# A change to a kernel

A Trainium2 kernel in raw Bass. Each change is traced through the code before it is run; then its result is given, and at the end why.

## The inputs

From the reference program:

~~~python
D_MODEL = 1024
BATCH = 1
SEQ = 256
DEPTH = 1
N_MEM = 256
SB_HEADS = 8
SB_HEAD_DIM = 64
SB_WIDTH = SB_HEADS * SB_HEAD_DIM
ML_HEADS = 4
ML_HEAD_DIM = 128
ML_WIDTH = ML_HEADS * ML_HEAD_DIM
ML_CONV = 4
ML_CHUNK = 128
XA_HEADS = 4
XA_HEAD_DIM = 128
XA_WIDTH = XA_HEADS * XA_HEAD_DIM
N_BRANCH = 3
D_FF = 2816
FF_CONV = 3
Q_BLOCK = 128
EPS = 1e-6
IN_SIZES = (SB_WIDTH, SB_WIDTH, SB_WIDTH, ML_WIDTH, ML_WIDTH, ML_WIDTH, ML_WIDTH,
            ML_HEADS, ML_HEADS, XA_WIDTH, N_BRANCH * D_MODEL)
IN_TOTAL = sum(IN_SIZES)
DEPTH_2 = 2
MEM_LEN = 256
HG_HEADS = 8
HG_KDIM = 128
HG_VDIM = 128
HG_QK_W = HG_HEADS * HG_KDIM
HG_WIDTH = HG_HEADS * HG_VDIM
HG_CHUNK = 64
MLA_HEADS = 8
MLA_NOPE = 64
MLA_ROPE = 32
MLA_VDIM = 64
MLA_WIDTH = MLA_HEADS * MLA_VDIM
MLA_Q_RANK = 256
MLA_KV_RANK = 128
ROPE_THETA = 10000.0
MEM_HEADS = 4
MEM_HDIM = 128
MEM_WIDTH = MEM_HEADS * MEM_HDIM
MIX_WIDTH = HG_WIDTH + MLA_WIDTH + MEM_WIDTH
IN_WIDTH = sum(IN_SIZES_2)
RMS_EPS = 1e-6
def setup_inputs(seed=0):
    out = dict(first_inputs(seed))
    for name, value in second_inputs(seed + 1).items():
        if name != "x":
            out[name + "_2"] = value
    return out
def setup_inputs(seed=0):
    import zlib
    import numpy as np
    out = dict(_drawn_inputs(seed))
    spreads = {}
    factors = {'g_mix': 3.499,
     'ml_conv_b': 8.0,
     'ml_b_i': 64.0,
     'ml_g_out': 8.0,
     'g_mem': 8.0,
     'xa_g_q': 8.0,
     'xa_g_k': 8.0,
     'g_ffn': 3.784,
     'ff_conv_b': 7.596,
     'mem_2': 6.149,
     'hgrn_lb_logits_2': 4.042,
     'hgrn_out_norm_2': 8.0,
     'mla_q_norm_2': 8.0,
     'mla_kv_norm_2': 8.0,
     'w_mla_uq_2': 4.52,
     'w_mla_uk_2': 5.019,
     'w_mla_uv_2': 2.892,
     'w_mem_k_2': 6.875,
     'w_mem_v_2': 5.94}
    for name, (base, spread) in spreads.items():
        noise = np.random.default_rng([zlib.crc32(name.encode()), seed]).standard_normal(out[name].shape)
        drawn = base * np.exp(spread * noise) if base else spread * noise
        out[name] = __import__('jax').numpy.asarray(drawn.astype(out[name].dtype))
    for name, factor in factors.items():
        out[name] = (out[name] * factor).astype(out[name].dtype)
    return out
~~~

## The kernel

This version passes the check below. Parts that the changes do not touch are left out, as marked.

~~~python
import contextlib
import math
import numpy as np
import concourse.bass as bass
from concourse import mybir
F32 = mybir.dt.float32
F32R = mybir.dt.float32r
U32 = mybir.dt.uint32
I32 = mybir.dt.int32
ALU = mybir.AluOpType
ACT = mybir.ActivationFunctionType
AX = mybir.AxisListType
P = 128
SEQ, DM = 256, 1024
NB = SEQ // P
KT = DM // P
EPS, LN_EPS, NEG = 1e-6, 1e-5, -1e30
LAYERS = 2
ALPHA = (2 * LAYERS) ** 0.25
SB_H, SB_D = 8, 64
ML_H, ML_D = 4, 128
XA_H, XA_D = 4, 128
D_FF = 2816
FT = D_FF // P
# ... lines 25 to 29 left out
HALVES = (64, 32, 16, 8, 4, 2, 1)
SMALL = HALVES[2:]
def constants():
# ... lines 33 to 60 left out
    tree = np.zeros((P, NB, 1 + len(HALVES), P), np.float32)
# ... lines 62 to 68 left out
    table = np.concatenate([np.asarray(a, np.float32) for a in parts.values()], 1)
    return np.ascontiguousarray(table), at, np.ascontiguousarray(tree.reshape(P, -1))
# ... lines 71 to 76 stand in the diff
    return loads[0][1], sum(n for _, _, n, _ in loads)
# ... lines 78 to 130 left out
FEATURE_MAJOR = ("if", "sbq", "sbk", "mlq", "mlk", "up", "memk", "memq", "memg", "mlag", "hgf", "hgq", "hgg")
N1, N2 = 38, 24
SLOTS = 4
SPLIT = 6
class Signals:
# ... lines 136 to 144 stand in the diff
        self.mem_in = new("mem_in")
        self.mem2_in = new("mem2_in")
        self.rows_in = new("rows_in")
# ... lines 148 to 150 left out
        self.w_lo = new("w_lo")
        self.w_used = new("w_used")
# ... lines 153 to 165 stand in the diff
        self.tok_half = new("tok_half")
        self.ln_x = new("ln_x")
        self.norm_r = new("norm_r")
        self.norm_x = new("norm_x")
        self.tr_done = new("tr_done")
        self.tr_hi = new("tr_hi")
        self.xa_ss = new("xa_ss")
        self.xa_r = new("xa_r")
        self.xa_n = new("xa_n")
# ... lines 175 to 260 left out
        self.ln_r = new("ln_r")
# ... lines 262 to 270 stand in the diff
    for L in range(LAYERS):
# ... lines 272 to 285 left out
        for to, b, e in runs:
# ... lines 287 to 295 left out
    with ctx:
        def sb(name, dims, dt=F32):
            return ctx.enter_context(nc.sbuf_tensor(name, dims, dt))
# ... lines 299 to 304 left out
        y_lo = sb("y_lo", [P, FT, SEQ], F32R)
# ... lines 306 to 317 stand in the diff
        epsb = sb("epsb", [P, 2])
        posi = sb("posi", [P, NB], I32)
        turns = sb("turns", [P, NB * ROPE // 2], I32)
        arena = sb("arena", [P, 16384])
        proj = [ctx.enter_context(nc.psum_tensor(f"proj{i}", [P, NB, 512], F32)) for i in range(2)]
        mix = ctx.enter_context(nc.psum_tensor("mix", [P, 4, 512], F32))
# ... lines 324 to 329 stand in the diff
        level = cst("level").bitcast(U32).rearrange("p (l t) -> p l t", t=32)
        def ar(at, *dims):
            v = arena[:, at:at + math.prod(dims)]
            if len(dims) == 2:
                return v.rearrange("p (a b) -> p a b", b=dims[1])
# ... lines 335 to 340 stand in the diff
            return v.unsqueeze(1).to_broadcast([v.shape[0], n, *v.shape[1:]])
        def f32(v):
            return v.bitcast(F32)
        s = Signals(lambda name: ctx.enter_context(nc.semaphore(name)))
        w_loaded = [ctx.enter_context(nc.semaphore(f"w_loaded{i}")) for i in range(SLOTS)]
# ... lines 346 to 348 left out
            def link(ins):
                count[0] += 1
                ins.then_inc(sem, 1)
                eng.wait_ge(sem, count[0])
# ... lines 353 to 355 left out
        def out_of(name, L):
            g = place[L, name]
            return evac[g % 2], g // 2 + 1
        def bank(name, L=None):
            return proj[place[L, name] % 2][:, :, :]
        def tiles(name, L=None):
            return bank(name, L).rearrange("p b (j t) -> p (b j) t", t=SEQ)
        def stage(n, L):
            return s.mixed, n if L is None else STAGES1 + STAGES2 * L + n
        def pieces_until(name, L):
# ... lines 366 to 372 stand in the diff
        SBQK, SBV = ar(9216, 8, SEQ), ar(11264, NB, 512)
# ... lines 374 to 380 left out
        ROWS = [ar(8208 + 256 * n, SEQ) for n in range(4)]
# ... lines 382 to 388 stand in the diff
        LQ, LK = ar(1024, NB, MLA_H, QK_D), ar(2560, NB, MLA_H, QK_D)
# ... lines 390 to 402 left out
        LF_hi = y_hi[:, 0:8, :].rearrange("p k t -> p (k t)").rearrange("p (b d) -> p b d", b=NB)
# ... lines 404 to 410 stand in the diff
            half = P if l == 0 else HALVES[l - 1]
            heads = slice(u // 2 * 2, u // 2 * 2 + 2)
# ... lines 413 to 419 left out
            return bass.AP(tensor=v.tensor, offset=v.offset, ap=[v.ap[0], [TRI, 2], [b_step, 2], [1, n]])
# ... lines 421 to 431 stand in the diff
                k, n = dims[c]
                view = raw[c % SLOTS][:, 0:k * n].rearrange("p (k c) -> p k c", c=n)
                for src, _, cols, shift in loads:
                    sp.dma_start(view[:, :, shift:shift + cols], src).then_inc(w_loaded[c % SLOTS], 16)
            sp.wait_ge(s.ln_x, 4 * LAYERS - 2)
            sp.dma_start(out[0, 0:P], X[:, 0, :]).then_inc(s.out_done, 16)
            for c in range(2):
                cols = slice(c * 512, (c + 1) * 512)
                sp.wait_ge(s.ln_x, 4 * LAYERS - 1 + c)
                sp.dma_start(out[0, P:SEQ, cols], X[:, 1, cols]).then_inc(s.out_done, 16)
# ... lines 442 to 460 stand in the diff
                pool.wait_ge(s.hg_z, 8 * L + 1)
                nc.gpsimd.memset(arena[:, 0:3584], 0.0).then_inc(s.hg_zero, 1)
                pool.wait_ge(s.hg_o, 4 * L + 4)
                pool.dma_start(LNG[:, :], a["ln_g_2"][L:L + 1, :].to_broadcast([P, DM])).then_inc(s.ln_in, 16)
                pool.dma_start(LNB[:, :], a["ln_b_2"][L:L + 1, :].to_broadcast([P, DM])).then_inc(s.ln_in, 16)
        @block.tensor
        def _(pe):
            mm = nc.tensor.matmul
            def project(name, L, hi, lo, tile0=0, ready=None, part=None, half=None):
# ... lines 470 to 477 left out
                for n in range(begin_at, end_at):
# ... lines 479 to 487 left out
                    if name.rstrip("0123456789") in FEATURE_MAJOR:
                        rows = min(cols, P)
                        for j in range(cols // rows):
                            o = o_feature[0:rows, j, :]
                            for i in range(k):
                                begin, end = seen + i == 0, seen + i == total - 1
# ... lines 494 to 511 left out
            def project_by_block(name, L, hi, lo, begin_at, half):
                ps, at, o_token = shape[L, name], number[L, name], bank(name, L)
                for b in range(NB):
                    tb = slice(b * P, (b + 1) * P)
                    k0 = sum(piece_dims(loads)[0] for loads in ps[:begin_at])
                    for n in range(begin_at, len(ps)):
# ... lines 518 to 522 left out
                        for i in range(k):
                            end = n == len(ps) - 1 and i == k - 1
# ... lines 525 to 532 left out
            def turn(n, src, tile0=0):
                for k in range(tile0, tile0 + n):
                    for b in range(NB):
                        last = nc.tensor.transpose(mix[:, k // 2, (k % 2) * SEQ + b * P:(k % 2) * SEQ + (b + 1) * P], src(k, b), ident)
                    if k % 2 or k == tile0 + n - 1:
                        last.then_inc(s.tr_done, 1)
# ... lines 539 to 557 left out
            def values(V, W, heads):
                for hh, h in enumerate(heads):
                    o = mix[64 * (h % 2):64 * (h % 2) + 64, 0, (hh // 2) * SEQ:(hh // 2 + 1) * SEQ]
# ... lines 561 to 592 stand in the diff
# ... lines 593 to 600 left out
            pe.wait_ge(*out_of("sbv", None))
            for grp, more in enumerate((("mlq", "mlk"), ("mlv", "mlo"))):
                project(more[0], None, act_hi, act_lo, part=(0, 1))
# ... lines 604 to 610 stand in the diff
                    q, k = SBQK[rows, h // 2, :], SBQK[rows, 4 + h // 2, :]
# ... lines 612 to 624 left out
                values(SBV, SBA, range(4 * grp, 4 * grp + 4)).then_inc(s.sb_y, 1)
# ... lines 626 to 631 left out
# ... lines 632 to 638 stand in the diff
# ... lines 639 to 671 left out
# ... lines 672 to 680 stand in the diff
# ... lines 681 to 683 left out
            pe.wait_ge(s.mem2_ok, 1)
            project("memk", None, MEM_hi, MEM_lo, part=(0, 2))
            pe.wait_ge(s.merged, 4)
            turn(KT, lambda k, b: MERGED[:, b, k * P:(k + 1) * P])
            project("memk", None, MEM_hi, MEM_lo, part=(2, 4))
            project("o0", None, act_hi, act_lo, ready=lambda k: pe.wait_ge(s.merged_lo, k))
# ... lines 690 to 699 left out
            def layer(L):
# ... lines 701 to 729 left out
                pe.wait_ge(*stage(2, L))
# ... lines 731 to 735 left out
                pe.wait_ge(*stage(3, L))
                project("uqa", L, C_hi, C_lo)
# ... lines 738 to 749 stand in the diff
# ... lines 750 to 897 left out
                if L + 1 < LAYERS:
                    project("hgout1", L, y_hi, y_lo, part=(1, 4), half=s.tok_half)
# ... lines 900 to 906 stand in the diff
        def _(act):
            fn = nc.scalar.activation
            split = [0]
            def split_until(n):
                while split[0] < n:
                    c = split[0]
                    act.wait_ge(w_loaded[c % SLOTS], loaded[c])
                    if c >= SPLIT:
                        act.wait_ge(s.w_used, c - SPLIT + 1)
                    w = dims[c][0] * dims[c][1]
                    fn(whi[c % SPLIT][:, 0:w], raw[c % SLOTS][:, 0:w], ACT.Copy).then_inc(s.w_hi, 1)
                    split[0] += 1
            def leave(name, L, dst, func=ACT.Copy):
                split_until(pieces_until(name, L))
                act.wait_ge(*done(name, L))
                if name.rstrip("0123456789") in FEATURE_MAJOR:
                    src = tiles(name, L)
                else:
                    src = bank(name, L)[:, :, 0:piece_dims(shape[L, name][0])[1]]
                fn(dst, src, func).then_inc(out_of(name, L)[0], 1)
            def leave_only(name, L, dst, func=ACT.Copy):
                act.wait_ge(*done(name, L))
                src = tiles(name, L) if name.rstrip("0123456789") in FEATURE_MAJOR else bank(name, L)
                fn(dst, src, func).then_inc(out_of(name, L)[0], 1)
            def rsqrt(dst, src, n, eps, count):
                link(fn(dst, src, ACT.Ln, bias=epsb[:, 0:1] if eps == EPS else epsb[:, 1:2], scale=1.0 / n))
                return fn(dst, dst, ACT.Exp, scale=-0.5)
# ... lines 934 to 938 left out
            def turned(what, L, n, dst, scale, at=0):
                banks, _ = TURN1[what] if L is None else TURN2[what]
                if L is not None:
                    banks += TURN1["end"][0] + TURN2["end"][0] * L
                for k in range(at, at + n):
                    if k % 2 == 0:
                        act.wait_ge(s.tr_done, banks + k // 2 + 1)
                    fn(dst[:, k, :], mix[:, k // 2, (k % 2) * SEQ:(k % 2 + 1) * SEQ], ACT.Copy, scale=scale(k)).then_inc(s.tr_hi, 1)
            def attend_exp(i, PB, scale):
                for h in range(4):
                    act.wait_ge(s.at_m, 4 * i + h + 1)
                    for b in range(NB):
                        n = 2 * h + b
                        fn(PB[:, n, :], mix[:, h, b * SEQ:(b + 1) * SEQ], ACT.Exp, bias=stat[:, 80 + n:81 + n], scale=scale,
                           accum_out=stat[:, 88 + n:89 + n]).then_inc(s.at_e, 1)
            def attend_turned(i, PT):
                for h in range(4):
                    act.wait_ge(s.at_t, 4 * i + h + 1)
                    fn(PT[:, 2 * h:2 * h + 2, :], mix[:, h, :].rearrange("p (m t) -> p m t", m=2), ACT.Copy).then_inc(s.at_tk, 1)
            def attend_out(i, PB, y0, gated):
                for n in range(2):
                    if gated:
                        act.wait_ge(s.at_g, 2 * (i - 1) + n + 1)
                        src = PB[:, 2 * n:2 * n + 2, :]
                    else:
                        act.wait_ge(s.at_y, 2 * i + n + 1)
# ... lines 965 to 1003 stand in the diff
# ... lines 1004 to 1007 left out
# ... lines 1008 to 1022 stand in the diff
            leave("sbq", None, SBQK[:, 0:4, :])
            for j in range(8):
                if j % 2 == 0:
                    act.wait_ge(s.xa_t, j // 2 + 1)
# ... lines 1027 to 1036 stand in the diff
                    act.wait_ge(s.sb_y, 1)
                z = mix[:, 0:4, 0:TRI]
                fn(SBA, z, ACT.Abs, scale=SB_D ** -0.5).then_inc(s.sb_a, 1)
                act.wait_ge(s.sb_a, grp + 1)
                link(fn(SBA, SBA, ACT.Exp, scale=-1.0))
                fn(SBA, SBA, ACT.Ln, bias=1.0).then_inc(s.sb_l, 1)
# ... lines 1043 to 1073 left out
            fn(MLD, MLD, ACT.Exp).then_inc(s.ml_de, 1)
# ... lines 1075 to 1077 left out
            rsqrt(stat[:, 56:64], stat[:, 48:56], ML_D, EPS, None).then_inc(s.ml_r, 1)
# ... lines 1079 to 1086 stand in the diff
                gate(1, c, 2)
# ... lines 1088 to 1124 left out
            def layer(L):
# ... lines 1126 to 1158 left out
                for b in range(NB):
                    last = fn(LK[:, b, :, 0:NOPE], bank("uk", L)[:, b, :].rearrange("p (h d) -> p h d", h=MLA_H), ACT.Copy)
# ... lines 1161 to 1167 stand in the diff
                    h = slice(4 * half, 4 * half + 4)
                    act.wait_ge(*out_of(f"hgf{half}", L))
                    link(fn(HT[:, h, :], HF[:, h, :], ACT.Abs))
                    return fn(HT[:, h, :], HT[:, h, :], ACT.Exp, scale=-1.0)
                def below_bound(half):
                    h = slice(4 * half, 4 * half + 4)
                    act.wait_ge(s.hg_u, 2 * L + half + 1)
# ... lines 1175 to 1312 left out
        def _(dve):
# ... lines 1314 to 1316 left out
            def split_until(n):
                while split[0] < n:
                    c = split[0]
                    w = dims[c][0] * dims[c][1]
                    dve.wait_ge(s.w_hi, c + 1)
                    tt(wlo[c % SPLIT][:, 0:w], raw[c % SLOTS][:, 0:w], f32(whi[c % SPLIT][:, 0:w]), ALU.subtract).then_inc(s.w_lo, 1)
                    split[0] += 1
# ... lines 1324 to 1328 left out
            def turned(what, L, n, hi, lo, scale, at=0, each=None):
                _, ntiles = TURN1[what] if L is None else TURN2[what]
                if L is not None:
                    ntiles += TURN1["end"][1] + TURN2["end"][1] * L
                for k in range(at, at + n):
                    if k % 2 == 0:
                        dve.wait_ge(s.tr_hi, ntiles + min(k + 2, at + n))
                    src = mix[:, k // 2, (k % 2) * SEQ:(k % 2 + 1) * SEQ]
                    if scale is None:
                        last = tt(lo[:, k, :], src, f32(hi[:, k, :]), ALU.subtract)
                    else:
                        last = stt(lo[:, k, :], src, scale(k), f32(hi[:, k, :]), ALU.mult, ALU.subtract)
                    if each is not None:
                        last.then_inc(each, 1)
                return last
            def attend_shares(i, PB, scale):
                for h in range(4):
                    dve.wait_ge(s.at_s, 4 * i + h + 1)
                    m = stat[:, 80 + 2 * h:82 + 2 * h]
                    link(nc.vector.tensor_reduce(m, mix[:, h, :].rearrange("p (b m) -> p b m", b=2), AX.X, ALU.max, negate=True))
                    ts(m, m, scale, None, ALU.mult).then_inc(s.at_m, 1)
                for h in range(4):
                    dve.wait_ge(s.at_e, 8 * i + 2 * h + 2)
                    l2 = stat[:, 88 + 2 * h:90 + 2 * h]
                    link(nc.vector.reciprocal(l2, l2))
                    tt(PB[:, 2 * h:2 * h + 2, :], PB[:, 2 * h:2 * h + 2, :], spread(l2, SEQ), ALU.mult).then_inc(s.at_p, 1)
            def attend_out(i, PB, y0, gate):
                for n in range(2):
                    hs = slice(2 * n, 2 * n + 2)
                    src = mix[:, n, :].rearrange("p (h t) -> p h t", h=2)
                    if gate is not None:
                        dve.wait_ge(s.at_y, 2 * i + n + 1)
                        tt(PB[:, hs, :], src, gate[:, hs, :], ALU.mult).then_inc(s.at_g, 1)
                        src = PB[:, hs, :]
# ... lines 1363 to 1366 left out
            def add_to_x(name, L):
                split_until(pieces_until(name, L))
                dve.wait_ge(*done(name, L))
                c = int(name[-1])
# ... lines 1371 to 1412 stand in the diff
                last = ts(ang[:, b * 16:(b + 1) * 16], cst("inv"), posf[:, b:b + 1], None, ALU.mult)
# ... lines 1414 to 1422 left out
            link(ts(cos, ang, math.pi / 2, None, ALU.add))
# ... lines 1424 to 1442 stand in the diff
                    for j in range(8):
# ... lines 1444 to 1491 left out
            src, dst = 0, 1
            for n in range(8):
# ... lines 1494 to 1496 left out
                src, dst = dst, src
# ... lines 1498 to 1507 left out
            def branch(br, c):
# ... lines 1509 to 1514 left out
                if br:
                    dve.wait_ge(*out_of(name, None))
                    tt(MERGED[:, :, cols], MERGED[:, :, cols], GTMP, ALU.add).then_inc(s.merged, 1)
                    dve.wait_ge(s.merged, c + (1 if br == 2 else 3))
# ... lines 1519 to 1521 left out
            link(stt(MLW, mix[:, 0:4, 0:TRI], ML_D ** -0.5, MLD, ALU.mult, ALU.mult))
# ... lines 1523 to 1529 stand in the diff
            num = mix[:, :, :].rearrange("p n (b x) -> p (n b) x", b=2)
# ... lines 1531 to 1538 left out
            nc.vector.tensor_reduce(stat[:, 48:56], MLSQ, AX.X, ALU.add).then_inc(s.ml_ss, 1)
# ... lines 1540 to 1543 left out
            last.then_inc(s.ml_h, 1)
# ... lines 1545 to 1551 stand in the diff
                split_until(pieces_until(f"gate1{c}", None))
# ... lines 1553 to 1556 left out
            dve.wait_ge(s.merged_lo, KT)
            nc.vector.memset(stat[:, 241:242], 0.0).then_inc(s.mixed, 1)
# ... lines 1559 to 1593 left out
            def layer(L):
# ... lines 1595 to 1629 left out
# ... lines 1630 to 1635 stand in the diff
                    cos, sin = over(trig[:, 0, b, :], MLA_H), over(trig[:, 1, b, :], MLA_H)
# ... lines 1637 to 1653 left out
                    link(tt(k2, v[2], v[3], ALU.add))
# ... lines 1655 to 1661 stand in the diff
                    for j in range(4 * half, 4 * half + 4):
                        last = ts(HX[:, j, :], HF[:, j, :], cur[:, 4 + j:5 + j], None, ALU.subtract)
                    link(last)
                    stt(HX[:, h, :], HX[:, h, :], -1.0, HX[:, h, :], ALU.mult, ALU.max).then_inc(s.hg_u, 1)
# ... lines 1666 to 1811 left out
                def normed(b):
# ... lines 1813 to 1819 left out
                    for c in range(2):
                        cols = slice(c * 512, (c + 1) * 512)
                        stt(X[:, b, cols], X[:, b, cols], r, LNB[:, cols], ALU.mult, ALU.add).then_inc(s.ln_x, 1)
# ... lines 1823 to 1826 left out
                if L + 1 < LAYERS:
# ... lines 1828 to 1834 stand in the diff
# ... lines 1835 to 1852 left out
                nc.vector.memset(stat[:, 243:244], 0.0).then_inc(s.mixed, 1)
# ... lines 1854 to 1857 left out
_INS = ["x", "mem", "g_mix", "w_in", "ml_conv_w", "ml_conv_b", "ml_b_i", "ml_b_f", "ml_g_out", "g_mem", "w_mem_kv",
        "xa_g_q", "xa_g_k", "w_sb_out", "w_ml_out", "w_xa_out", "w_o", "g_ffn", "w_up", "ff_conv_w", "ff_conv_b",
# ... lines 1860 to 1871 stand in the diff
# ... lines 1872 to 1874 left out
~~~

## The check

Each version is built for the chip and then run in the instruction-level simulator with its race detector on. The run must end, and the outputs must be finite and agree with the reference within bounds. A version can fail by a data race, a semaphore race, a deadlock, NaN or inf, wrong values, a read of memory that it has not written, or a refusal by the build. The simulator fills memory that was never written with NaN and refuses most reads of bytes that still belong to an earlier tile.

## Change 1, to the kernel above

~~~diff
--- before.py
+++ after.py
@@ -71,6 +71,23 @@
 CONST, CONST_AT, TREE = constants()
 TURN_PARTS = (6.28125, 0.0019350051879882812, 3.019916050561733e-07)
 PI = 3.1415925
+def by_column(*rows):
+    return np.concatenate([v.reshape(-1, P).T for v in rows], 1)
+PARAM_NAMES = {"block1": ("g_mix", "g_mem", "g_ffn", "ml_conv_w", "ml_conv_b"), "ffn": ("ff_conv_w", "ff_conv_b"),
+               "heads": ("xa_g_q", "xa_g_k", "hgrn_out_norm_2", "mla_q_norm_2", "mla_kv_norm_2"), "logits": ("hgrn_lb_logits_2",)}
+PARAMS = {"block1": 0, "ffn": 8 * KT, "heads": 8 * KT + 8 * FT, "logits": 8 * KT + 8 * FT + 10,
+          "bias": 10 * KT + 8 * FT + 10, "end": 10 * KT + 8 * FT + 18}
+def laid_out(inputs):
+    named = {name: np.asarray(inputs[name]) for name in _INS}
+    arrays = {name: np.ascontiguousarray(named[name]) for name in _WHOLE}
+    bias = np.concatenate([named["ml_b_i"][0], named["ml_b_f"][0]])
+    columns = [by_column(*(named[name] for name in names)) for names in PARAM_NAMES.values()]
+    arrays["params"] = np.ascontiguousarray(np.concatenate([*columns, np.broadcast_to(bias, (P, 2 * ML_H))], 1))
+    for name in ("mem", "mem_2"):
+        arrays[name] = np.ascontiguousarray(named[name][0].T.reshape(KT, P, SEQ).transpose(1, 0, 2))
+    arrays["positions"] = np.ascontiguousarray(named["positions_2"][0].reshape(NB, P).T)
+    arrays["const"], arrays["tree"] = CONST, TREE
+    return arrays
 def piece(w, row, k, col, n):
     return [(w[row:row + k * P, col:col + n].rearrange("(k p) c -> p k c", p=P), k, n, 0)]
 def piece_dims(loads):
@@ -136,9 +153,7 @@
     def __init__(self, new):
         self.consts = new("consts")
         self.ident_in = new("ident_in")
-        self.gains_in = new("gains_in")
         self.params = new("params")
-        self.par_ok = new("par_ok")
         self.x_in = new("x_in")
         self.tree_in = new("tree_in")
         self.mem2_ok = new("mem2_ok")
@@ -153,13 +168,18 @@
         self.mixed = new("mixed")
         self.act_chain = new("act_chain")
         self.dve_chain = new("dve_chain")
-        self.par_t = new("par_t")
         self.tree_ok = new("tree_ok")
         self.lb_a = new("lb_a")
         self.lb_b = new("lb_b")
         self.trig_in = new("trig_in")
         self.trig_a = new("trig_a")
+        self.mem_rest = new("mem_rest")
+        self.mem_hi = new("mem_hi")
         self.mem_lo = new("mem_lo")
+        self.mem_sq = new("mem_sq")
+        self.mem_sum = new("mem_sum")
+        self.mem_ss = new("mem_ss")
+        self.mem2_hi = new("mem2_hi")
         self.x_lo = new("x_lo")
         self.merged_lo = new("merged_lo")
         self.ffn_lo = new("ffn_lo")
@@ -262,9 +282,9 @@
         self.ln_s = new("ln_s")
         self.eps_ok = new("eps_ok")
         self.merged = new("merged")
-STAGES1, STAGES2 = 8, 5
-TURN1 = {"mem": (0, 0), "h": (4, 8), "ml": (8, 16), "mem2": (10, 20), "merged": (14, 28), "ffn": (18, 36), "end": (22, 44)}
-TURN2 = {"x": (0, 0), "c": (4, 8), "mem2": (6, 11), "end": (10, 19)}
+STAGES1, STAGES2 = 6, 5
+TURN1 = {"h": (0, 0), "ml": (4, 8), "merged": (6, 12), "ffn": (10, 20), "end": (14, 28)}
+TURN2 = {"x": (0, 0), "c": (4, 8), "end": (6, 11)}
 UNITS = 8
 def stack_kernel(nc, a, out):
     groups = [((None, name), ps) for name, ps in block1_groups(a)]
@@ -306,12 +326,9 @@
         tree = sb("tree_r", [P, NB, 1 + len(HALVES), P], F32R)
         X = sb("X", [P, NB, DM])
         const = sb("const", [P, CONST.shape[1]])
-        cols1 = sb("cols1", [P, 8, KT])
-        cols2 = sb("cols2", [P, 4, 2 * FT])
-        cols3 = sb("cols3", [P, 10])
-        lb = sb("lb", [P, 4, KT])
+        par = sb("par", [P, PARAMS["end"]])
+        lb = sb("lb", [P, 2, KT])
         cur = sb("cur", [P, 4 + 2 * KT])
-        rowbias = sb("rowbias", [P, 8])
         gout = sb("gout", [P, ML_H * ML_D])
         trig = sb("trig", [P, 2, NB, ROPE // 2])
         stat = sb("stat", [P, 256])
@@ -324,6 +341,11 @@
         def cst(name):
             b, e = CONST_AT[name]
             return const[:, b:e]
+        cols1 = par[:, PARAMS["block1"]:PARAMS["ffn"]].rearrange("p (v k) -> p v k", k=KT)
+        cols2 = par[:, PARAMS["ffn"]:PARAMS["heads"]].rearrange("p (v k) -> p v k", k=2 * FT)
+        cols3 = par[:, PARAMS["heads"]:PARAMS["logits"]]
+        logits = par[:, PARAMS["logits"]:PARAMS["bias"]].rearrange("p (v k) -> p v k", k=KT)
+        rowbias = par[:, PARAMS["bias"]:PARAMS["end"]]
         ident, ones = cst("ident"), cst("ones")
         tri = cst("tri").rearrange("p (b t) -> p b t", b=NB)
         pick = cst("pick").rearrange("p (h m) -> p h m", h=ML_H)
@@ -335,6 +357,7 @@
             if len(dims) == 3:
                 return v.rearrange("p (a b c) -> p a b c", b=dims[1], c=dims[2])
             return v
+        ONE4 = stat[:, 244:248]
         def spread(v, n):
             return v.unsqueeze(len(v.shape)).to_broadcast([*v.shape, n])
         def over(v, n):
@@ -366,7 +389,7 @@
             return min(number[L, name][-1] + SPLIT, len(pieces))
         def ahead_of(name, L, n):
             return min(number[L, name][n] + SPLIT, len(pieces))
-        MEM = ar(4096, NB, DM)
+        MEM, MEM_SQ, MEM_SUM = ar(14336, KT, SEQ), ar(4096, KT, SEQ), ar(8192, SEQ)
         XN = ar(6144, NB, DM)
         QK, QKV = ar(0, 16, P), ar(2048, NB, 512)
         QK_SQ, QKT, XP, XPT = ar(3072, 16, P), ar(5120, 8, SEQ), ar(3072, 8, SEQ), ar(7168, 8, SEQ)
@@ -382,7 +405,7 @@
         GATE, MERGED, GTMP = ar(9232, NB, DM), ar(11280, NB, DM), ar(0, NB, 512)
         FU = [ar(n * 1024, 4, SEQ) for n in range(2)]
         FG = [ar(2048 + n * 512, 2, SEQ) for n in range(2)]
-        MEM2_AT = {None: ar(14336, NB, DM), 0: ar(12288, NB, DM)}
+        MEM2_AT = {None: ar(14336, KT, SEQ), 0: ar(12288, KT, SEQ)}
         CK = ar(0, NB, Q_RANK + KV_RANK + ROPE)
         MQT, MGT, MKT, MV = ar(4096, 4, SEQ), ar(1024, 4, SEQ), ar(10240, 4, SEQ), ar(11264, NB, 512)
         MP, MPT = ar(6144, 8, SEQ), ar(8192, 8, SEQ)
@@ -404,7 +427,6 @@
         LF_lo = y_lo[:, 0:8, :].rearrange("p k t -> p (k t)").rearrange("p (b d) -> p b d", b=NB)
         C_hi, C_lo = y_hi[:, 8:11, :], y_lo[:, 8:11, :]
         MEM_hi, MEM_lo = y_hi[:, 14:22, :], y_lo[:, 14:22, :]
-        STG8, STG44, STG10, STG16 = arena[0:8, 14336:15360], arena[0:44, 15360:15872], arena[0:10, 15872:16000], arena[0:16, 16000:16128]
         TREE_IN = ar(12288, 2048)
         def halves(mul, u, i):
             l = 4 * (u % 2) + i
@@ -421,11 +443,11 @@
         block = ctx.enter_context(nc.Block())
         @block.sync
         def _(sp):
-            sp.dma_start(const[:, 0:P], a["const"][:, 0:P]).then_inc(s.ident_in, 16)
-            for b in range(NB):
-                sp.dma_start(MEM[:, b, :], a["mem"][0, b * P:(b + 1) * P]).then_inc(s.mem_in, 16)
             for c, loads in enumerate(pieces):
-                if c == SLOTS:
+                if c in (0, 2):
+                    half = slice(c * KT // 4, c * KT // 4 + KT // 2)
+                    sp.dma_start(MEM[:, half, :], a["mem"][:, half, :]).then_inc(s.mem_rest if c else s.mem_in, 16)
+                if c == SLOTS + 1:
                     sp.dma_start(X[:, :, :], a["x"][0].rearrange("(b p) d -> p b d", p=P)).then_inc(s.x_in, 16)
                 if c >= SLOTS:
                     sp.wait_ge(s.w_lo, c - SLOTS + 1)
@@ -442,19 +464,16 @@
             sp.wait_ge(s.out_done, 48)
         @block.gpsimd
         def _(pool):
-            pool.wait_ge(s.x_in, 16)
+            pool.wait_ge(s.w_lo, 4 * SLOTS)
             pool.dma_start(TREE_IN[:, :], a["tree"]).then_inc(s.tree_in, 16)
-            pool.dma_start(rowbias[:, 0:4], a["ml_b_i"].to_broadcast([P, 4])).then_inc(s.rows_in, 16)
-            pool.dma_start(rowbias[:, 4:8], a["ml_b_f"].to_broadcast([P, 4])).then_inc(s.rows_in, 16)
             pool.dma_start(gout[:, :], a["ml_g_out"].rearrange("l h d -> l (h d)").to_broadcast([P, 512])).then_inc(s.rows_in, 16)
-            for b in range(NB):
-                pool.dma_start(posi[:, b:b + 1], a["positions_2"][0, b * P:(b + 1) * P].rearrange("(p c) -> p c", c=1)).then_inc(s.rows_in, 16)
-            mem2 = a["mem_2"][0].rearrange("(b p) d -> p b d", p=P)
+            pool.dma_start(posi[:, :], a["positions"]).then_inc(s.rows_in, 16)
+            mem2 = a["mem_2"]
             pool.wait_ge(s.ml_s, 1)
             pool.dma_start(MEM2_AT[None], mem2).then_inc(s.mem2_in, 16)
             for L in range(LAYERS):
                 if L + 1 < LAYERS:
-                    pool.wait_ge(*(stage(8, None) if L == 0 else stage(STAGES2, L - 1)))
+                    pool.wait_ge(*(stage(6, None) if L == 0 else stage(STAGES2, L - 1)))
                     pool.dma_start(MEM2_AT[L], mem2).then_inc(s.mem2_in, 16)
                 pool.wait_ge(s.hg_lt, 2 * L + 2)
                 pool.wait_ge(s.hg_n, L + 1)
@@ -561,32 +580,21 @@
                     mm(o, V[:, 0, h * 64:(h + 1) * 64], W[:, hh, 0:SEQ], start=True, stop=False)
                     last = mm(o[:, P:SEQ], V[:, 1, h * 64:(h + 1) * 64], W[:, hh, SEQ:TRI], start=False, stop=True)
                 return last
+            project("xak", None, MEM_hi, MEM_lo, ready=lambda k: pe.wait_ge(s.mem_lo, k))
+            pe.wait_ge(s.mem_sum, 1)
+            for b in range(NB):
+                last = mm(mix[:, 3, 4 * b:4 * b + 4], MEM_SUM[:, b * P:(b + 1) * P], ONE4, start=True, stop=True)
+            last.then_inc(s.mem_ss, 1)
+            project("xav", None, MEM_hi, MEM_lo, part=(0, 2))
+            pe.wait_ge(s.norm_x, 1)
             pe.wait_ge(s.ident_in, 16)
-            pe.wait_ge(s.gains_in, 16 * 3)
-            for v in range(3):
-                last = nc.tensor.transpose(mix[:, 0, v * 8:(v + 1) * 8], STG8[:, v * P:(v + 1) * P], ident[0:8, 0:8])
-            last.then_inc(s.par_t, 1)
+            turn(KT, lambda k, b: XN[:, b, k * P:(k + 1) * P])
+            project("xav", None, MEM_hi, MEM_lo, part=(2, 4))
             pe.wait_ge(*stage(1, None))
-            pe.wait_ge(s.mem_in, 32)
-            turn(KT, lambda k, b: MEM[:, b, k * P:(k + 1) * P])
-            project("xak", None, MEM_hi, MEM_lo, ready=lambda k: pe.wait_ge(s.mem_lo, k))
-            pe.wait_ge(*stage(2, None))
-            pe.wait_ge(s.norm_x, 1)
-            turn(KT, lambda k, b: XN[:, b, k * P:(k + 1) * P])
-            project("xav", None, MEM_hi, MEM_lo)
-            pe.wait_ge(*stage(3, None))
-            pe.wait_ge(s.params, 16 * 10)
-            for v in range(3, 8):
-                nc.tensor.transpose(mix[:, 0, v * 8:(v + 1) * 8], STG8[:, v * P:(v + 1) * P], ident[0:8, 0:8])
-            for v in range(4):
-                nc.tensor.transpose(mix[:, 1, v * 44:(v + 1) * 44], STG44[:, v * P:(v + 1) * P], ident[0:44, 0:44])
-            nc.tensor.transpose(mix[:, 2, 0:10], STG10, ident[0:10, 0:10])
-            nc.tensor.transpose(mix[:, 2, 16:32], STG16, ident[0:16, 0:16]).then_inc(s.par_t, 1)
             project("xaq", None, act_hi, act_lo)
             project("sbq", None, act_hi, act_lo)
             project("sbk", None, act_hi, act_lo, part=(0, 1))
             pe.wait_ge(s.xa_n, 1)
-            pe.wait_ge(s.par_ok, 1)
             for j in range(8):
                 for b in range(NB):
                     last = nc.tensor.transpose(mix[:, j // 2, (j % 2) * SEQ + b * P:(j % 2) * SEQ + (b + 1) * P], QK[:, (j // 4) * 8 + b * 4 + j % 4, :], ident)
@@ -604,7 +612,7 @@
                 if grp:
                     pe.wait_ge(s.sb_yl, 1)
                 else:
-                    pe.wait_ge(*stage(4, None))
+                    pe.wait_ge(*stage(2, None))
                 for hh in range(4):
                     h = 4 * grp + hh
                     rows = slice(64 * (h % 2), 64 * (h % 2) + 64)
@@ -632,7 +640,7 @@
             project("gate00", None, act_hi, act_lo, part=(1, 3))
             LF, NLF = stat[:, 32:40].rearrange("p (b h) -> p b h", b=NB), stat[:, 40:48].rearrange("p (b h) -> p b h", b=NB)
             IF = stat[:, 0:16].rearrange("p (b h) -> p b h", b=NB)
-            pe.wait_ge(*stage(5, None))
+            pe.wait_ge(*stage(3, None))
             pe.wait_ge(s.ml_lf, 1)
             for b in range(NB):
                 mm(mix[0:4, 0, 0:SEQ], NLF[:, b, :], tri[:, b, :], start=b == 0, stop=False, skip_group_check=True)
@@ -672,9 +680,7 @@
             pe.wait_ge(s.ml_h, 1)
             turn(4, lambda k, b: MLY[:, b, k, :])
             project("gate21", None, act_hi, act_lo)
-            pe.wait_ge(*stage(6, None))
-            pe.wait_ge(s.mem2_in, 16)
-            turn(KT, lambda k, b: MEM2_AT[None][:, b, k * P:(k + 1) * P])
+            pe.wait_ge(*stage(4, None))
             for c in range(2):
                 project(f"out2{c}", None, y_hi, y_lo, 0)
             for c in range(2):
@@ -738,12 +744,7 @@
                 project("uqb", L, C_hi, C_lo)
                 project("uk", L, C_hi, C_lo, 2)
                 project("uv", L, C_hi, C_lo, 2)
-                if L + 1 < LAYERS:
-                    pe.wait_ge(s.mem2_in, 16 * L + 32)
-                    turn(KT, lambda k, b: MEM2_AT[L][:, b, k * P:(k + 1) * P])
                 project("hgf0", L, act_hi, act_lo)
-                if L + 1 < LAYERS:
-                    pe.wait_ge(s.mem2_ok, L + 2)
                 pe.wait_ge(s.mla_r, L + 1)
                 for n, src in enumerate((LQ, LK)):
                     for h in range(MLA_H):
@@ -900,7 +901,9 @@
                 else:
                     project_by_block("hgout1", L, y_hi, y_lo, 1, s.tok_half)
                 if L + 1 < LAYERS:
+                    pe.wait_ge(s.mem2_ok, L + 2)
                     project("memk", L, MEM_hi, MEM_lo)
+            pe.wait_ge(s.tree_ok, 1)
             for L in range(LAYERS):
                 layer(L)
         @block.scalar
@@ -965,39 +968,33 @@
                         src = mix[:, n, :].rearrange("p (h t) -> p h t", h=2)
                     fn(y_hi[:, y0 + 2 * n:y0 + 2 * n + 2, :], src, ACT.Copy).then_inc(s.at_yh, 1)
             link = links(act, s.act_chain)
-            for v, src in enumerate((a["g_mix"][0], a["g_mem"][0], a["g_ffn"][0])):
-                act.dma_start(STG8[:, v * P:(v + 1) * P], src.rearrange("(j p) -> j p", p=P)).then_inc(s.gains_in, 16)
-            act.dma_start(STG8[:, 384:896].rearrange("j (t p) -> j t p", p=P),
-                           a["ml_conv_w"][0].rearrange("t (j p) -> j t p", p=P)).then_inc(s.params, 16)
-            act.dma_start(STG8[:, 896:1024], a["ml_conv_b"][0].rearrange("(j p) -> j p", p=P)).then_inc(s.params, 16)
-            act.dma_start(STG44[:, 0:384].rearrange("j (t p) -> j t p", p=P),
-                           a["ff_conv_w"][0].rearrange("t (j p) -> j t p", p=P)).then_inc(s.params, 16)
-            act.dma_start(STG44[:, 384:512], a["ff_conv_b"][0].rearrange("(j p) -> j p", p=P)).then_inc(s.params, 16)
-            act.dma_start(STG10[0:1, :], a["xa_g_q"]).then_inc(s.params, 16)
-            act.dma_start(STG10[1:2, :], a["xa_g_k"]).then_inc(s.params, 16)
-            act.dma_start(STG10[2:4, :], a["hgrn_out_norm_2"]).then_inc(s.params, 16)
-            act.dma_start(STG10[4:8, :], a["mla_q_norm_2"].rearrange("l (j p) -> (l j) p", p=P)).then_inc(s.params, 16)
-            act.dma_start(STG10[8:10, :], a["mla_kv_norm_2"]).then_inc(s.params, 16)
-            act.dma_start(STG16[:, :], a["hgrn_lb_logits_2"].rearrange("l (j p) -> (l j) p", p=P)).then_inc(s.params, 16)
+            act.dma_start(par[:, :], a["params"]).then_inc(s.params, 16)
+            act.dma_start(const[:, 0:P], a["const"][:, 0:P]).then_inc(s.ident_in, 16)
             act.wait_ge(s.eps_ok, 1)
             nc.scalar.preload_act_table(ACT.Copy)
-            act.wait_ge(*stage(1, None))
-            turned("mem", None, KT // 2, MEM_hi, lambda k: cols1[:, 1, k:k + 1])
-            split_until(1)
-            turned("mem", None, KT // 2, MEM_hi, lambda k: cols1[:, 1, k:k + 1], KT // 2)
+            def mem_upper(tiles):
+                for k in tiles:
+                    fn(MEM_hi[:, k, :], MEM[:, k, :], ACT.Copy, scale=cols1[:, 1, k:k + 1]).then_inc(s.mem_hi, 1)
+            act.wait_ge(s.params, 16)
+            act.wait_ge(s.mem_in, 16)
+            mem_upper(range(KT // 2))
             split_until(2)
-            FIRST_SS, FIRST_R = stat[:, 232:236], stat[:, 236:240]
+            act.wait_ge(s.mem_rest, 16)
+            mem_upper(range(KT // 2, KT))
+            split_until(SLOTS)
+            fn(MEM_SQ, MEM, ACT.Square).then_inc(s.mem_sq, 1)
+            split_until(SLOTS + 1)
+            FIRST_SS, FIRST_R = stat[:, 232:234], stat[:, 236:240]
+            act.wait_ge(s.x_in, 16)
             for b in range(NB):
-                last = fn(XN[:, b, :], MEM[:, b, :], ACT.Square, accum_out=FIRST_SS[:, b:b + 1])
+                last = fn(XN[:, b, :], X[:, b, :], ACT.Square, accum_out=FIRST_SS[:, b:b + 1])
             link(last)
-            split_until(SLOTS)
-            act.wait_ge(s.x_in, 16)
-            act.dma_start(const[:, P:], a["const"][:, P:]).then_inc(s.consts, 16)
-            for b in range(NB):
-                last = fn(XN[:, b, :], X[:, b, :], ACT.Square, accum_out=FIRST_SS[:, 2 + b:3 + b])
-            link(last)
-            rsqrt(FIRST_R, FIRST_SS, DM, EPS, None).then_inc(s.norm_r, 1)
-            split_until(SLOTS + 1)
+            split_until(SLOTS + 2)
+            fn(FIRST_R[:, 2:4], FIRST_SS, ACT.Ln, bias=epsb[:, 0:1], scale=1.0 / DM)
+            act.wait_ge(s.mem_ss, 1)
+            link(fn(FIRST_R[:, 0:2], mix[:, 3, 0:8].rearrange("p (b c) -> p b c", c=4)[:, :, 0], ACT.Ln, bias=epsb[:, 0:1], scale=1.0 / DM))
+            fn(FIRST_R, FIRST_R, ACT.Exp, scale=-0.5).then_inc(s.norm_r, 1)
+            split_until(pieces_until("xak", None))
             def leave_mem(name, dst):
                 split_until(pieces_until(name, None))
                 act.wait_ge(s.norm_r, 1)
@@ -1008,15 +1005,7 @@
             turned("h", None, KT, act_hi, lambda k: cols1[:, 0, k:k + 1])
             leave_mem("xak", QK[:, 8:16, :].rearrange("p (b h) d -> p b (h d)", b=NB))
             leave_mem("xav", QKV)
-            act.wait_ge(s.tree_in, 16)
-            fn(tree[:, :, :, :].rearrange("p b l t -> p (b l t)"), TREE_IN, ACT.Copy).then_inc(s.tree_ok, 1)
-            act.wait_ge(s.lb_a, 1)
-            LBX = stat[:, 96:112]
-            link(fn(stat[:, 112:128], LBX, ACT.Abs))
-            link(fn(stat[:, 112:128], stat[:, 112:128], ACT.Exp, scale=-1.0))
-            fn(stat[:, 112:128], stat[:, 112:128], ACT.Ln, bias=1.0).then_inc(s.lb_b, 1)
-            act.wait_ge(s.trig_in, 1)
-            fn(trig[:, :, :, :].rearrange("p c b r -> p (c b r)"), trig[:, :, :, :].rearrange("p c b r -> p (c b r)"), ACT.Sin).then_inc(s.trig_a, 1)
+            act.dma_start(const[:, P:], a["const"][:, P:]).then_inc(s.consts, 16)
             leave("xaq", None, QK[:, 0:8, :].rearrange("p (b h) d -> p b (h d)", b=NB))
             act.wait_ge(s.xa_ss, 1)
             rsqrt(stat[:, 16:32], stat[:, 0:16], XA_D, EPS, None).then_inc(s.xa_r, 1)
@@ -1027,10 +1016,20 @@
                 fn(QKT[:, j, :], mix[:, j // 2, (j % 2) * SEQ:(j % 2 + 1) * SEQ], ACT.Copy, scale=cols3[:, j // 4:j // 4 + 1]).then_inc(s.xa_tk, 1)
             leave("sbk", None, SBQK[:, 4:8, :])
             attend_exp(0, XP, XA_D ** -0.5)
+            split_until(ahead_of("sbv", None, 1))
+            act.wait_ge(s.tree_in, 16)
+            fn(tree[:, :, :, :].rearrange("p b l t -> p (b l t)"), TREE_IN, ACT.Copy).then_inc(s.tree_ok, 1)
+            act.wait_ge(s.lb_a, 1)
+            LBX = stat[:, 96:112]
+            link(fn(stat[:, 112:128], LBX, ACT.Abs))
+            link(fn(stat[:, 112:128], stat[:, 112:128], ACT.Exp, scale=-1.0))
+            fn(stat[:, 112:128], stat[:, 112:128], ACT.Ln, bias=1.0).then_inc(s.lb_b, 1)
+            act.wait_ge(s.trig_in, 1)
+            fn(trig[:, :, :, :].rearrange("p c b r -> p (c b r)"), trig[:, :, :, :].rearrange("p c b r -> p (c b r)"), ACT.Sin).then_inc(s.trig_a, 1)
             leave("sbv", None, SBV)
             attend_turned(0, XPT)
             attend_out(0, XP, 0, False)
-            act.wait_ge(*stage(4, None))
+            act.wait_ge(*stage(2, None))
             for grp in range(2):
                 act.wait_ge(s.sb_z, grp + 1)
                 if grp:
@@ -1079,8 +1078,8 @@
             gate(2, 0, 0)
             turned("ml", None, 4, y_hi[:, 8:12, :], lambda k: 1.0)
             gate(2, 1, 0)
-            act.wait_ge(*stage(6, None))
-            turned("mem2", None, KT, MEM_hi, lambda k: 1.0)
+            act.wait_ge(s.mem2_in, 16)
+            fn(MEM_hi, MEM2_AT[None], ACT.Copy).then_inc(s.mem2_hi, 1)
             for c in range(2):
                 split_until(pieces_until(f"out2{c}", None))
             for c in range(2):
@@ -1161,7 +1160,8 @@
                 last.then_inc(out_of("uk", L)[0], 1)
                 leave("uv", L, LV)
                 if L + 1 < LAYERS:
-                    turned("mem2", L, KT, MEM_hi, lambda k: 1.0)
+                    act.wait_ge(s.mem2_in, 16 * L + 32)
+                    fn(MEM_hi, MEM2_AT[L], ACT.Copy).then_inc(s.mem2_hi, 1)
                 act.wait_ge(s.mla_r, L + 1)
                 leave("hgf0", L, HF[:, 0:4, :])
                 def below_one(half):
@@ -1371,42 +1371,47 @@
                 x = X[:, :, c * 512:(c + 1) * 512]
                 tt(x, bank(name, L), x, ALU.add).then_inc(out_of(name, L)[0], 1)
             link = links(dve, s.dve_chain)
+            nc.vector.memset(ONE4, 1.0)
             nc.vector.memset(epsb[:, 0:1], EPS)
             nc.vector.memset(epsb[:, 1:2], LN_EPS).then_inc(s.eps_ok, 1)
-            dve.wait_ge(s.par_t, 1)
-            copy(cols1[:, 0:3, :].rearrange("p v k -> p (v k)"), mix[:, 0, 0:24]).then_inc(s.mixed, 1)
-            dve.wait_ge(*stage(1, None))
-            turned("mem", None, KT // 2, MEM_hi, MEM_lo, lambda k: cols1[:, 1, k:k + 1], each=s.mem_lo)
-            split_until(1)
-            turned("mem", None, KT // 2, MEM_hi, MEM_lo, lambda k: cols1[:, 1, k:k + 1], KT // 2, s.mem_lo)
-            dve.wait_ge(s.mem_lo, KT)
-            nc.vector.memset(stat[:, 240:241], 0.0).then_inc(s.mixed, 1)
+            def mem_lower(tiles):
+                for k in tiles:
+                    if k % 2 == 0:
+                        dve.wait_ge(s.mem_hi, k + 2)
+                    stt(MEM_lo[:, k, :], MEM[:, k, :], cols1[:, 1, k:k + 1], f32(MEM_hi[:, k, :]), ALU.mult, ALU.subtract).then_inc(s.mem_lo, 1)
+            dve.wait_ge(s.params, 16)
+            mem_lower(range(KT // 2))
+            split_until(2)
+            mem_lower(range(KT // 2, KT))
             split_until(SLOTS)
-            dve.wait_ge(s.x_in, 16)
+            dve.wait_ge(s.mem_sq, 1)
+            nc.vector.tensor_reduce(MEM_SUM, MEM_SQ.rearrange("p k t -> p t k"), AX.X, ALU.add).then_inc(s.mem_sum, 1)
+            split_until(SLOTS + 2)
             norm(0, X, 238)
-            split_until(SLOTS + 1)
+            split_until(SLOTS + 4)
             turned("h", None, KT, act_hi, act_lo, lambda k: cols1[:, 0, k:k + 1]).then_inc(s.mixed, 1)
             split_until(pieces_until("xak", None))
             split_until(pieces_until("xav", None))
-            dve.wait_ge(s.par_t, 2)
-            copy(cols1[:, 3:8, :].rearrange("p v k -> p (v k)"), mix[:, 0, 24:64])
-            copy(cols2[:, :, :].rearrange("p v k -> p (v k)"), mix[:, 1, 0:176])
-            copy(cols3[:, :], mix[:, 2, 0:10])
-            copy(lb[:, 0:2, :].rearrange("p v k -> p (v k)"), mix[:, 2, 16:32]).then_inc(s.par_ok, 1)
-            dve.wait_ge(s.par_ok, 1)
+            split_until(pieces_until("xaq", None))
+            for name in ("xak", "xaq"):
+                dve.wait_ge(*out_of(name, None))
+            link(tt(QK_SQ, QK, QK, ALU.mult))
+            nc.vector.tensor_reduce(stat[:, 0:16], QK_SQ, AX.X, ALU.add).then_inc(s.xa_ss, 1)
+            dve.wait_ge(s.xa_r, 1)
+            tt(QK, QK, spread(stat[:, 16:32], P), ALU.mult).then_inc(s.xa_n, 1)
+            split_until(pieces_until("sbq", None))
+            split_until(pieces_until("sbk", None))
+            attend_shares(0, XP, XA_D ** -0.5)
             dve.wait_ge(s.consts, 16)
             LBX, LBL = stat[:, 96:112], stat[:, 112:128]
-            tt(LBX[:, 0:8], lb[:, 0, :], lb[:, 1, :], ALU.subtract)
-            tt(LBX[:, 8:16], lb[:, 1, :], lb[:, 0, :], ALU.subtract).then_inc(s.lb_a, 1)
+            tt(LBX[:, 0:8], logits[:, 0, :], logits[:, 1, :], ALU.subtract)
+            tt(LBX[:, 8:16], logits[:, 1, :], logits[:, 0, :], ALU.subtract).then_inc(s.lb_a, 1)
             nc.vector.memset(cur[:, 4:12], NEG)
             nc.vector.memset(cur[:, 12:20], 0.0)
             copy(cur[:, 0:1], cols3[:, 2:3])
             copy(cur[:, 1:3], cols3[:, 4:6])
             copy(cur[:, 3:4], cols3[:, 8:9])
-            dve.wait_ge(s.lb_b, 1)
-            link(stt(LBX, LBX, 0.0, LBL, ALU.max, ALU.add))
-            ts(lb[:, 2:4, :].rearrange("p v k -> p (v k)"), LBX, -1.0, None, ALU.mult)
-            dve.wait_ge(s.rows_in, 80)
+            dve.wait_ge(s.rows_in, 32)
             posf, ang, k = stat[:, 128:130], stat[:, 130:162], stat[:, 162:194]
             link(copy(posf, posi[:, :]))
             for b in range(NB):
@@ -1424,19 +1429,10 @@
             link(ts(k, cos, PI, -2 * math.pi, ALU.is_gt, ALU.mult))
             link(tt(cos, cos, k, ALU.add))
             ts(cos, cos, PI, -PI, ALU.min, ALU.max).then_inc(s.trig_in, 1)
-            dve.wait_ge(s.trig_a, 1)
-            dve.wait_ge(s.tree_ok, 1)
-            split_until(pieces_until("xaq", None))
-            for name in ("xak", "xaq"):
-                dve.wait_ge(*out_of(name, None))
-            link(tt(QK_SQ, QK, QK, ALU.mult))
-            nc.vector.tensor_reduce(stat[:, 0:16], QK_SQ, AX.X, ALU.add).then_inc(s.xa_ss, 1)
-            dve.wait_ge(s.xa_r, 1)
-            tt(QK, QK, spread(stat[:, 16:32], P), ALU.mult).then_inc(s.xa_n, 1)
-            split_until(pieces_until("sbq", None))
-            split_until(pieces_until("sbk", None))
-            attend_shares(0, XP, XA_D ** -0.5)
             split_until(pieces_until("sbv", None))
+            dve.wait_ge(s.lb_b, 1)
+            link(stt(LBX, LBX, 0.0, LBL, ALU.max, ALU.add))
+            ts(lb[:, :, :].rearrange("p v k -> p (v k)"), LBX, -1.0, None, ALU.mult)
             attend_out(0, XP, 0, None).then_inc(s.mixed, 1)
             def convolve(taps):
                 for d in taps:
@@ -1523,7 +1519,7 @@
             tt(MLW, MLW, over(cst("causal"), 4), ALU.mult).then_inc(s.ml_w, 1)
             dve.wait_ge(*out_of("mlo", None))
             mlo = MLO[:, :, :, :].rearrange("p b h d -> p b (h d)")
-            dve.wait_ge(s.rows_in, 80)
+            dve.wait_ge(s.rows_in, 32)
             tt(mlo, mlo, over(gout[:, :], NB), ALU.mult)
             branch(0, 1)
             dve.wait_ge(s.ml_num, 1)
@@ -1545,7 +1541,8 @@
             split_until(pieces_until("gate20", None))
             turned("ml", None, 4, y_hi[:, 8:12, :], y_lo[:, 8:12, :], None).then_inc(s.mixed, 1)
             split_until(pieces_until("gate21", None))
-            turned("mem2", None, KT, MEM_hi, MEM_lo, None).then_inc(s.mem2_ok, 1)
+            dve.wait_ge(s.mem2_hi, 1)
+            tt(MEM_lo, MEM2_AT[None], f32(MEM_hi), ALU.subtract).then_inc(s.mem2_ok, 1)
             for c in range(2):
                 branch(2, c)
             for c in range(2):
@@ -1630,6 +1627,7 @@
                 turned("c", L, 3, C_hi, C_lo, lambda k: cur[:, 1 + k:2 + k]).then_inc(s.mixed, 1)
                 for name in ("hgq0", "uqa", "uqb", "uk", "uv"):
                     split_until(pieces_until(name, L))
+                dve.wait_ge(s.trig_a, 1)
                 for name in ("uqa", "uqb", "uk"):
                     dve.wait_ge(*out_of(name, L))
                 for b in range(NB):
@@ -1655,7 +1653,8 @@
                     last = copy(LK[:, b, :, NOPE:QK_D], over(t, MLA_H))
                 last.then_inc(s.mla_r, 1)
                 if L + 1 < LAYERS:
-                    turned("mem2", L, KT, MEM_hi, MEM_lo, None).then_inc(s.mem2_ok, 1)
+                    dve.wait_ge(s.mem2_hi, L + 2)
+                    tt(MEM_lo, MEM2_AT[L], f32(MEM_hi), ALU.subtract).then_inc(s.mem2_ok, 1)
                 def bound_gap(half):
                     dve.wait_ge(*out_of(f"hgf{half}", L))
                     h = slice(4 * half, 4 * half + 4)
@@ -1828,7 +1827,7 @@
                     copy(cur[:, 0:1], cols3[:, 3:4])
                     copy(cur[:, 1:3], cols3[:, 6:8])
                     copy(cur[:, 3:4], cols3[:, 9:10])
-                    copy(cur[:, 4:20], lb[:, 2:4, :].rearrange("p v k -> p (v k)"))
+                    copy(cur[:, 4:20], lb[:, :, :].rearrange("p v k -> p (v k)"))
                 split_until(pieces_until("hgout1", L))
                 for b in range(NB):
                     if b:
@@ -1860,12 +1859,13 @@
         "w_down", "mem_2", "positions_2", "w_in_2", "hgrn_lb_logits_2", "hgrn_out_norm_2", "mla_q_norm_2",
         "mla_kv_norm_2", "w_mla_uq_2", "w_mla_uk_2", "w_mla_uv_2", "w_mem_k_2", "w_mem_v_2", "w_out_2", "ln_g_2",
         "ln_b_2"]
+_WHOLE = ["x", "w_in", "ml_g_out", "w_mem_kv", "w_sb_out", "w_ml_out", "w_xa_out", "w_o", "w_up", "w_down", "w_in_2", "w_mla_uq_2",
+          "w_mla_uk_2", "w_mla_uv_2", "w_mem_k_2", "w_mem_v_2", "w_out_2", "ln_g_2", "ln_b_2"]
 def kernel(**inputs):
     import concourse.bacc as bacc
     from concourse.bass_utils import run_bass_kernel_spmd
     nc = bacc.Bacc("TRN2", target_bir_lowering=False, num_devices=1, dynamic_dma_scratch_size=2048)
-    arrays = {name: np.ascontiguousarray(inputs[name]) for name in _INS}
-    arrays["const"], arrays["tree"] = CONST, TREE
+    arrays = laid_out(inputs)
     aps = {name: nc.dram_tensor(f"in_{name}", v.shape, mybir.dt.from_np(v.dtype), kind="ExternalInput").ap()
            for name, v in arrays.items()}
     out = nc.dram_tensor("out", (1, SEQ, DM), F32, kind="ExternalOutput").ap()
~~~

### Trace

1. Hunks in order.
   - Host code: `PARAMS`, `by_column` and `laid_out` pack gains, logits and biases into `params`, and transpose `mem`, `mem_2` and positions.
   - `Signals`: drops `gains_in`, `par_ok`, `par_t`; adds `mem_rest`, `mem_hi`, `mem_sq`, `mem_sum`, `mem_ss`, `mem2_hi`.
   - `STAGES1` goes 8 to 6; `TURN1` and `TURN2` lose the mem entries.
   - Tiles: `par` replaces cols1/2/3 and rowbias; `lb` is halved; `ONE4` is stat 244:248; MEM moves to arena 14336, with MEM_SQ 4096 and MEM_SUM 8192.
   - sp: MEM arrives in two halves, X at c == 5. Pool: tree waits for `w_lo` 16; rows_in totals 32.
   - PE: mem transposes and parameter transposes go; a ones-matmul fills mix bank 3.
   - ACT and DVE: new mem split, reordered constants, tree and trig; mem2 split straight from SBUF; trig_a and tree_ok waits move.

2. Parameter columns. block1 is 8+8+8+32+8 = 64 = 8*KT. ffn is 3*44+44 = 176 = 8*FT. heads is 1+1+2+4+2 = 10; logits is 16; bias is 8. So logits start at 250, bias at 266, end 274, matching `PARAMS`. `reshape(-1, P).T` gives column t*8+j, the order the old transposes produced. `posi` gets `[P, NB]` with block b in column b. The views are read by ACT and DVE after `wait_ge(s.params, 16)`. Counts: gout 16 + posi 16 = 32, as both rows_in waits ask.

3. Early memory values. `mem` becomes `[P, 8, 256]`, feature-major, so no transpose is needed. Halves: c=0 gives 0:4, c=2 gives 4:8, each on its own semaphore. ACT increments `mem_hi` per tile; DVE waits 2, 4, 6, 8, and reads MEM only after ACT's DMA wait. `mem_lo` reaches 8, serving the `ready` waits of xak.

4. Sum of squares. ACT writes MEM_SQ (4096..6144); DVE reduces over k into MEM_SUM (8192..8448); XN (6144..8192) lies between, untouched. PE waits `mem_sum` 1, and ONE4's memset is earlier on the same DVE queue. Does bank 3 clash with the h turn? ACT reads it after `mem_ss`, then gives norm_r, DVE gives norm_x, and PE waits norm_x before turning. The two `start=True` matmuls share a bank, but neither accumulates later; the Trainium skill says such a start clears bits, not data. Ln of columns 0 and 4 lands in FIRST_R 0:2, X's in 2:4, and the link precedes Exp.

5. Startup cycle? ACT: 4 tiles, pieces 0-1, 4 tiles, pieces 2-3, square, piece 4, X, piece 5, then `mem_ss`. Loading piece 4 needs `w_lo` 1; DVE's `split_until(2)` gives 2. X follows piece 4's load. DVE reaches 4 before `mem_sq`, then 6. PE's xak needs 4 pieces; xav part (0, 2) needs 6. ACT then splits to 3+6 = 9; piece 8 needs `w_used` 3 and `w_lo` 5, both available. DVE goes to 8 after norm; xav's last pieces, 6 and 7, are covered. No cycle.

6. Middle of block 1. With four pieces per projection, xaq takes the split to 17, so `w_lo` 16 is met before ACT waits `tree_in`. ACT's `split_until(ahead_of("sbv", None, 1))` reaches 27, whose piece 26 needs `w_used` 21, so the first sbv piece must be consumed. The PE lines for that are left out; nothing printed makes that piece depend on `attend_turned`. DVE supplies lb_a and trig_in before its own split of sbv, and ACT gives lb_b before asking for trig_in, so these meet.

7. Moved constants. `consts` is now waited for after attend_shares(0). Stick-breaking's ACT work follows stage(2), which DVE signals after that wait. DVE drops tree_ok, but lb_b comes after the tree copy on ACT's queue, so arena 12288..14336 is released before later DVE writers. PE waits tree_ok before the layers. DVE waits trig_a before the rotations.

8. Stage and turn counts. mixed: h 1, attend 2, then 3, ml 4, merged 5, ffn 6. Printed waits are renumbered 1 to 4 and Pool's 8 to 6. A literal 7 in the left-out PE lines cannot be excluded, but none is printed. TURN1: h 4/8, ml 2/4, merged 4/8, ffn 4/8 gives 14/28. TURN2: x 4/8 and c 2/3 gives 6/11.

9. mem2. MEM2_AT[None] is loaded after ml_s, long after MEM's last reader. ACT waits 16, writes MEM_hi and increments `mem2_hi`; DVE waits 1. ACT earlier waited for xav's completion, so overwriting MEM_hi is ordered. PE waits mem2_ok 1 before memk. In layer 0: mem2_in 32, mem2_hi 2, mem2_ok 2 before memk, consistent.

10. Is there a new reader hazard on MEM2_AT[0], 12288..14336? Formerly PE read it before `project("hgf0")`, so ACT's `leave("hgf0", L, HF...)` followed that read. Now DVE reads it after `mla_r`, while ACT, released by the same `mla_r`, may write HF. Only HF overlapping 12288..14336 would make that a race. HF's address is in left-out lines; printed tiles such as LQ, LK, MKT and MV lie below 12288. This stays open, with no printed overlap.

11. Operands. The fp32 matmul takes `[128,128]` by `[128,4]` into PSUM; the mem2 subtraction has two SBUF inputs starting at partition 0; the strided PSUM read on ACT is aligned. All legal. XPT later covers MEM_SUM, but ACT writes it after PE's at_t, behind PE's matmuls.

12. Weighing: no certain fault appears. The riskiest new access is DVE's layer read of MEM2_AT[0] against ACT's HF write, undecided by printed lines; a stale stage number comes next. Bank 3's new use is closed by `pe.wait_ge(s.norm_x, 1)`. The forecast is a pass, with a data race as the chief alternative.

Verdict before the run: it passes the check (chance of passing: 77 in 100).

### Result

The version passed the check. It also gave the right result on a Trainium2 chip.

## Why change 1 passed

A near version failed with a semaphore race:

~~~text
SemaphoreRace: Activation (I-8257) waits for semaphore $106 mem_in >= 16, which can be met by SP (I-52) (incremented it to 16) and also by SP (I-55) (incremented it to 32): on hardware the wait may pass after either.
~~~

From that version to this one:

~~~diff
--- before.py
+++ after.py
@@ -174,4 +174,5 @@
         self.trig_in = new("trig_in")
         self.trig_a = new("trig_a")
+        self.mem_rest = new("mem_rest")
         self.mem_hi = new("mem_hi")
         self.mem_lo = new("mem_lo")
@@ -446,5 +447,5 @@
                 if c in (0, 2):
                     half = slice(c * KT // 4, c * KT // 4 + KT // 2)
-                    sp.dma_start(MEM[:, half, :], a["mem"][:, half, :]).then_inc(s.mem_in, 16)
+                    sp.dma_start(MEM[:, half, :], a["mem"][:, half, :]).then_inc(s.mem_rest if c else s.mem_in, 16)
                 if c == SLOTS + 1:
                     sp.dma_start(X[:, :, :], a["x"][0].rearrange("(b p) d -> p b d", p=P)).then_inc(s.x_in, 16)
@@ -979,5 +980,5 @@
             mem_upper(range(KT // 2))
             split_until(2)
-            act.wait_ge(s.mem_in, 32)
+            act.wait_ge(s.mem_rest, 16)
             mem_upper(range(KT // 2, KT))
             split_until(SLOTS)
~~~

One place where this change can break, as the near version shows, is the arrival of `mem` in two DMAs. SP issues `MEM[:, half, :]` at c = 0 and c = 2. The `sp.wait_ge(s.w_lo, ...)` gate applies only from `c >= SLOTS`, so both can be in flight at once. What keeps it right is `.then_inc(s.mem_rest if c else s.mem_in, 16)`: each half raises its own semaphore to 16. ACT waits `mem_in` 16 before tiles 0 to 3 and `mem_rest` 16 before tiles 4 to 7. DVE reads `MEM` only behind `mem_hi`, hence after those waits.

The near version put both halves on `mem_in`, with ACT waiting 16 and then 32. Its message says the wait for 16 can be met by SP I-52 (to 16) and also by I-55 (to 32): the first and second half, the only DMAs on SP that raise `mem_in`. The rule comes from the message and agrees with the DMA page of the Trainium skill: each DMA's 16 is made of separate engine completions, so two DMAs in flight on one semaphore can fill the count before the first has landed. ACT could then scale tiles not yet loaded. That harm on a chip was not run.

The trace in hindsight. The forecast was right. Step 3 decided it: "each on its own semaphore", with both ACT waits at 16, is the separation whose loss failed the near version. It did not test what one shared semaphore would do, and step 12 ranked another access as riskiest.

Step 10 left open whether `HF` overlaps `MEM2_AT[0]`; the passing run, with its race detector, shows no such race there. Step 8's worry about a stale stage number is settled too, since the run ended with right values. Steps 5 and 6 rested partly on left-out piece lists, step 8 on the unprinted third and sixth `mixed` increments, and step 10 on `HF`'s unprinted address.

To carry over. When a load is split into several DMAs so that work can start on the first part, check that nothing lets two of them be in flight on one semaphore with a wait for the first part's count; each part that is waited for by itself needs its own semaphore or an ordering wait.
